# A change to a kernel

A Trainium2 kernel in raw Bass. Each change is traced through the code before it is run; then its result is given, and at the end why.

## The inputs

From the reference program:

~~~python
D_MODEL = 1024
BATCH = 1
SEQ = 256
DEPTH = 2
MEM_LEN = 256
EPS = 1e-6
D_FF = 2816
CONV_WIDTH = 3
CONV_CH = D_MODEL // 2
SWA_HEADS = 8
SWA_KV_HEADS = 2
SWA_HEAD_DIM = 64
WINDOW = 128
MOBA_HEADS = 8
MOBA_KV_HEADS = 4
MOBA_HEAD_DIM = D_MODEL // MOBA_HEADS
MOBA_BLOCK = 256
MOBA_TOPK = 3
MOBA_Q_CHUNK = 16
REL_BUCKETS = 32
REL_MAX_DIST = 128
REL_HEADS = SWA_HEADS
XA_HEADS = 4
XA_HEAD_DIM = 128
XA_W = XA_HEADS * XA_HEAD_DIM
N_EVEN = (DEPTH + 1) // 2
N_ODD = DEPTH // 2
SWA_Q_W = SWA_HEADS * SWA_HEAD_DIM
SWA_KV_W = SWA_KV_HEADS * SWA_HEAD_DIM
EVEN_IN = 3 * CONV_CH + SWA_Q_W + 2 * SWA_KV_W
EVEN_MIX = CONV_CH + SWA_Q_W
MOBA_Q_W = MOBA_HEADS * MOBA_HEAD_DIM
MOBA_KV_W = MOBA_KV_HEADS * MOBA_HEAD_DIM
ODD_IN = MOBA_Q_W + 2 * MOBA_KV_W
DEPTH_2 = 1
CHUNK = 64
D_PLE = 256
D_CONV = 512
CONV_WIDTH_2 = 31
N_HEADS_GLA = 4
D_GLA_K = 256
D_GLA_V = 512
HEAD_K = D_GLA_K // N_HEADS_GLA
HEAD_V = D_GLA_V // N_HEADS_GLA
GATE_RANK = 16
GATE_TAU = 16.0
def setup_inputs(seed=0):
    out = dict(first_inputs(seed))
    for name, value in second_inputs(seed + 1).items():
        if name != "x":
            out[name + "_2"] = value
    return out
def setup_inputs(seed=0):
    import zlib
    import numpy as np
    out = dict(_drawn_inputs(seed))
    spreads = {}
    factors = {'ffn1_norm': 3.516,
     'ev_sinks': 4.247,
     'xa_norm': 8.0,
     'mem_norm': 8.0,
     'ffn2_norm': 5.214,
     'conv_b_2': 3.878,
     'conv_ln_g_2': 3.096,
     'conv_ln_b_2': 8.0,
     'gate_b_2': 3.905,
     'gla_norm_2': 3.432,
     'ffn2_norm_2': 3.567,
     'ple_norm_2': 7.155}
    for name, (base, spread) in spreads.items():
        noise = np.random.default_rng([zlib.crc32(name.encode()), seed]).standard_normal(out[name].shape)
        drawn = base * np.exp(spread * noise) if base else spread * noise
        out[name] = __import__('jax').numpy.asarray(drawn.astype(out[name].dtype))
    for name, factor in factors.items():
        out[name] = (out[name] * factor).astype(out[name].dtype)
    return out
~~~

## The kernel

This version passes the check below. Parts that the changes do not touch are left out, as marked.

~~~python
from contextlib import ExitStack
import numpy as np
import concourse.bass as bass
from concourse import mybir
P = 128
T = 256
NT = T // P
D = 1024
KD = D // P
FF = 2816
# ... lines 11 to 20 stand in the diff
RAW = 3
SPL = 6
LEAD = SPL - 1
# ... lines 24 to 34 left out
AX = mybir.AxisListType
VECTORS, COL_OF, _at = [], {}, 0
# ... lines 37 to 42 left out
    COL_OF[_name] = _at
# ... lines 44 to 59 left out
    def next(self, name, n=1):
        self.seen[name] += n
        self.eng.wait_ge(self.sems[name], self.seen[name])
    def skip(self, name, n):
        self.seen[name] += n
def build(nc, a, out):
    units = []
    def col_unit(w, c0):
        units.append((COLS, w.rearrange("(k p) f -> p k f", p=P)[:, :, c0:c0 + UC]))
# ... lines 69 to 82 left out
    def cols_of(w, c0, n):
        for c in range(c0, c0 + n, UC):
            col_unit(w, c)
# ... lines 86 to 88 left out
    for l in range(2):
        ffn(a["ffn1_w_gate"][l], a["ffn1_w_up"][l], a["ffn1_w_down"][l])
        if l == 0:
            w = a["ev_w_in"][0]
# ... lines 93 to 100 stand in the diff
            cols_of(a["xa_w_q"][l], 0, 512)
# ... lines 102 to 110 stand in the diff
    ffn(w[:, 0:FF], w[:, FF:2 * FF], a["ffn1_w_out_2"][0])
# ... lines 112 to 127 left out
    for u, (kind, _) in enumerate(units):
        in_slot[u % RAW] += 32 if kind == PAIRED else 16
        landed.append(in_slot[u % RAW])
    with ExitStack() as ctx:
# ... lines 132 to 139 left out
        yT_hi = sb("yT_hi", [P, KD, T], F32R)
        yT_lo = sb("yT_lo", [P, KD, T], F32R)
# ... lines 142 to 146 left out
        bias = sb("bias", [P, 8, T])
# ... lines 148 to 152 left out
        scale_row = sb("scale_row", [P, T])
        small = sb("small", [P, 256])
# ... lines 155 to 157 left out
        spread = sb("spread", [8, 384])
# ... lines 159 to 164 stand in the diff
        sink, neg_sink = small[:, 8:16], small[:, 16:24]
        neg_max, top = small[:, 24:48], small[:, 48:72]
# ... lines 167 to 175 left out
        probT = arena[:, 3072:6144].rearrange("p (g c) -> p g c", c=512)
# ... lines 177 to 180 left out
        q_sb = arena[:, 6144:8192].rearrange("p (h t) -> p h t", t=T)
        k_sb = arena[:, 8192:9216].rearrange("p (h t) -> p h t", t=T)
        v_sb = arena[:, 9216:10240].rearrange("p (t d) -> p t d", t=NT)
        mem_k = arena[:, 10240:11264].rearrange("p (h t) -> p h t", t=T)
        mem_v = arena[:, 11264:12288].rearrange("p (t d) -> p t d", t=NT)
        col_rows = arena[:, 2176:2432].rearrange("p (a c) -> p a c", a=2)
        swa_k, swa_v = k_sb[:, 0, :], arena[:, 9216:9472].rearrange("p (t d) -> p t d", t=NT)
        conv_c = arena[:, 7168:8192].rearrange("p (n c) -> p n c", n=2)
        conv_u = arena[:, 8448:8960]
        conv_v = arena[:, 9472:9988].rearrange("p (n c) -> p n c", n=2)
# ... lines 191 to 223 left out
        names = """vectors_loaded first_gains_loaded first_gains_psum x_loaded x1_loaded first_half_loaded mem_loaded table_loaded sinks_loaded gain_loaded rank_loaded
            p_loaded gla_gain_loaded spread_stored spread_shifted bias_loaded out_stored
            pool_const spread_ready bias_masked gla_const rank_zero tap_diags
            vectors_psum cols_ready
# ... lines 228 to 234 stand in the diff
        sem = {n: ctx.enter_context(nc.semaphore(n)) for n in names}
        raw_ready = [ctx.enter_context(nc.semaphore(f"raw_ready{i}")) for i in range(RAW)]
# ... lines 237 to 242 stand in the diff
            hi, lo = w_hi[:, v % SPL, :], w_lo[:, v % SPL, :]
            if kind == ROWS:
                return slot[:, (v % 2) * HALF:(v % 2 + 1) * HALF], hi, lo
            if kind == COLS:
                src = slot.rearrange("p (k f) -> p k f", k=KD)[:, :, (v % 2) * P:(v % 2 + 1) * P]
                return src, *(m.rearrange("p (k f) -> p k f", k=KD) for m in (hi, lo))
            if kind == PAIRED:
                src = slot.rearrange("p (h k i d) -> p i k h d", k=KD, h=2, i=2)[:, v % 2]
# ... lines 251 to 319 left out
        def _(pool):
# ... lines 321 to 343 left out
            pool.dma_start(bias[:, :, :], by_distance).then_inc(sem["bias_loaded"], 16)
            pool.wait_ge(sem["bias_loaded"], 16)
            pool.affine_select(out=bias[:, :, :], in_=bias[:, :, :], compare_op=ALU.is_gt, fill=MASKED, base=0,
# ... lines 347 to 353 stand in the diff
            pool.wait_ge(sem["max_ready"], 6)
            pool.dma_start(bias[:, :, :], by_distance).then_inc(sem["bias_loaded"], 16)
            pool.wait_ge(sem["half_done"], 2 * ffns[3][0])
# ... lines 357 to 371 left out
            for tile in range(DVE_TILES, 4):
                hi, lo = (memT_hi, memT_lo) if tile == 2 else (yT_hi, yT_lo)
                for m, first, n in ((hi, 0, 16), (lo, 16, CONV_TAPS - 16)):
                    m = m[:, :, :].rearrange("p k t -> p (k t)").bitcast(F32)
                    with pool.Fori(0, n) as j:
# ... lines 377 to 383 stand in the diff
                pool.tensor_tensor(m, m, scale_row[:, None, :].to_broadcast([P, 2, T]), ALU.mult)\
                    .then_inc(sem["scaled"], 1)
        N_GLA_CONST = 5 + 2 + 3
        @block.scalar
        def _(act):
            c = Counter(act, sem)
            v_next = [0]
            def split(i=None, v=None):
# ... lines 392 to 397 left out
                elif v % 2 == 0 or v == 1:
                    need = landed[v // 2]
                    act.wait_ge(raw_ready[slot], need if i is None else need + 16 * LOOP_HALVES // 2 // RAW * i)
                if v >= SPL:
                    need = v - SPL + 1
                    act.wait_ge(sem["half_done"], need if i is None else need + LOOP_HALVES * i)
# ... lines 404 to 407 left out
            def splits(n):
                for _ in range(n):
                    split()
# ... lines 411 to 430 left out
            def norm(gain, loaded=False):
                if loaded:
                    xT_his(gain, xT_hi)
                    mean_square(0)
                    mean_square(1)
                    return
                c.next("residual", 2)
                mean_square(0)
                xT_his(gain, xT_hi, ks=range(4))
                c.next("residual", 2)
                mean_square(1)
                xT_his(gain, xT_hi, ks=range(4, KD))
                split()
# ... lines 444 to 450 left out
                    act.wait_ge(sem["half_done"], plus(g_half + 2, LOOP_HALVES))
                    act.activation(gate_part[:, :, :], bank[:, 0:2, T:2 * T], ACT.Copy).then_inc(sem["gate_part_ready"], 1)
                def up_low():
                    act.wait_ge(sem["half_done"], plus(g_half + 4, LOOP_HALVES))
# ... lines 455 to 501 left out
            def evac(n, dst, b, func=ACT.Copy, src=None):
                act.wait_ge(sem["half_done"], n)
                src = bank[:, b, :] if src is None else src
                act.activation(dst, src, func).then_inc(sem["nat_sb"], 1)
            def evac_nat(n, dst, b, func=ACT.Copy):
                act.wait_ge(sem["half_done"], n)
                for t in range(NT):
                    last = act.activation(dst[:, t, :], halves(bank[:, b, :])[:, t, :], func, scale=rstd[:, t:t + 1])
# ... lines 510 to 523 stand in the diff
                        last = act.activation(sink_e[:, 4 * g:4 * g + nh], sink_in[:, 4 * g:4 * g + nh], ACT.Exp)
                    last.then_inc(sem["exp_ready"], 1)
                    yield g
            def probT_copies(groups, which):
# ... lines 528 to 534 stand in the diff
                    c.next("out_psum")
                    d, s = dst(n)
                    act.activation(d, s, ACT.Copy).then_inc(sem["y_hi_ready"], 1)
# ... lines 538 to 545 left out
            splits(LEAD - 1)
            memory_squares()
# ... lines 548 to 565 stand in the diff
            splits(2)
            next(soft)
            act.wait_ge(sem["conv_v_ready"], 1)
# ... lines 569 to 573 left out
            next(soft)
# ... lines 575 to 630 stand in the diff
# ... lines 631 to 642 left out
            act.activation(g_l, g_l, ACT.Exp).then_inc(sem["act_step"], 1)
            c.next("act_step")
            act.activation(g_l, g_l, ACT.Ln, bias=1.0).then_inc(sem["act_step"], 1)
# ... lines 646 to 658 left out
                act.wait_ge(sem["proj_sb"], PROJ_BEFORE_2 + 4 + n)
                m = sig_b[:, 2 * n:2 * n + 2, :]
                act.activation(m, m, ACT.Sigmoid).then_inc(sem["nat_sb"], 1)
# ... lines 662 to 692 left out
                act.activation(yT_hi[:, pair, :], conv_acc[:, pair, :], ACT.Copy).then_inc(sem["y_hi_ready"], 1)
# ... lines 694 to 716 left out
            act.wait_ge(sem["half_done"], n_half)
# ... lines 718 to 728 left out
        def _(dve):
            c = Counter(dve, sem)
            v_next = [0]
            def link(ins, name="dve_step"):
                ins.then_inc(sem[name], 1)
                c.next(name)
            def split(i=None, v=None):
                v = v_next[0] if v is None else v
                if v >= n_half:
                    return
                dve.wait_ge(sem["hi_ready"], v + 1 if i is None else v + 1 + LOOP_HALVES * i)
                src, hi, lo = raw_half(v)
                dve.tensor_tensor(lo, src, hi.bitcast(F32), ALU.subtract).then_inc(sem["lo_ready"], 1)
                if i is None:
                    v_next[0] += 1
            def splits(n):
                for _ in range(n):
                    split()
# ... lines 747 to 763 left out
            def xT_los(gain, hi, lo, by_bank=False, ks=range(KD)):
                for k in ks:
                    if by_bank:
                        if k % 2 == 0:
                            c.next("xT_hi_ready")
                        src = bank[:, 4 + k // 2, (k % 2) * T:(k % 2 + 1) * T]
                    else:
                        c.next("xT_hi_ready")
                        src = bank[:, k, 0:T]
                    last = dve.scalar_tensor_tensor(lo[:, k, :], src, gain_of(gain, k),
# ... lines 774 to 780 stand in the diff
                    xT_los(gain, xT_hi, xT_lo, ks=range(4))
                    dve.wait_ge(sem["half_done"], n_done)
                    residual_part(1, 1, scale)
# ... lines 784 to 791 stand in the diff
                last.then_inc(sem["diag_ready"], 1)
# ... lines 793 to 804 left out
            def scale_copy(b):
                c.next("scale_psum")
                link(dve.tensor_copy(scale_row[:, :], bank[:, b, 0:T]), "scale_ready")
            def scaled(n, dst, b):
                dve.wait_ge(sem["half_done"], n)
                dve.tensor_tensor(dst, halves(bank[:, b, :]), scale_row[:, None, :].to_broadcast([P, 2, T]), ALU.mult)\
                    .then_inc(sem["proj_sb"], 1)
# ... lines 812 to 877 left out
            def ffn(late=False):
# ... lines 879 to 892 left out
# ... lines 893 to 918 stand in the diff
                for g, (t, heads, nk) in enumerate(groups):
                    c.next("exp_ready")
# ... lines 921 to 928 left out
                    last.then_inc(sem["probs_ready"], 1)
                    yield g
            def probT_copies(groups, which):
# ... lines 932 to 938 stand in the diff
                    lo, src, hi = dst(n)
                    dve.tensor_tensor(lo, src, hi.bitcast(F32), ALU.subtract).then_inc(sem["y_lo_ready"], 1)
# ... lines 941 to 952 left out
# ... lines 953 to 962 stand in the diff
            dve.wait_ge(sem["sinks_loaded"], 16)
# ... lines 964 to 984 stand in the diff
                    ch = 2 * n + i
                    link(dve.tensor_scalar(y[:, i, :], conv_v[:, i, 0:T], cols[:, w + ch:w + ch + 1], None, ALU.mult))
                    for j in (1, 2):
# ... lines 988 to 997 stand in the diff
            next(norms)
# ... lines 999 to 1001 left out
            next(norms)
            splits(2)
# ... lines 1004 to 1012 stand in the diff
                    .then_inc(sem["conv_ready"], 1)
# ... lines 1014 to 1059 stand in the diff
            splits(2)
# ... lines 1061 to 1065 left out
            splits(2)
# ... lines 1067 to 1087 stand in the diff
            dve.wait_ge(sem["half_done"], v + 2)
            dve.tensor_tensor(rank_x[:, :], bank[:, 0, 0:T], scale_row[:, :], ALU.mult).then_inc(sem["proj_sb"], 1)
# ... lines 1090 to 1111 left out
            dve.wait_ge(sem["proj_sb"], P1 + 3)
# ... lines 1113 to 1124 left out
                dve.wait_ge(sem["nat_sb"], NAT_BEFORE_2 + 2 + 2 * n)
                dve.wait_ge(sem["scaled"], 6 + n + 1)
# ... lines 1127 to 1165 left out
            dve.wait_ge(sem["nat_sb"], NAT_BEFORE_2 + 8)
# ... lines 1167 to 1194 left out
            y_lo(2, lambda n: (yT_lo[:, pairs[n], :], conv_acc[:, pairs[n], :], yT_hi[:, pairs[n], :]))
# ... lines 1196 to 1201 stand in the diff
            dve.wait_ge(sem["gain_loaded"], 32)
            dve.wait_ge(sem["half_done"], n_half - 4)
# ... lines 1204 to 1246 left out
        def _(pe):
# ... lines 1248 to 1260 left out
            X, Y, MEM, HID = (xT_hi, xT_lo), (yT_hi, yT_lo), (memT_hi, memT_lo), (hid_hi, hid_lo)
# ... lines 1262 to 1277 left out
                    last.then_inc(sem["half_done"], 1)
            def two_units(before_last=None):
                vs = [take() for _ in range(4)]
                opening(vs, lambda n, k: products(bank[:, n // 2, (n % 2) * T:(n % 2 + 1) * T], w_cols(vs[n], k),
                                                  xk(X, k), n % 2 == 0 and k == 0, k == KD - 1, shared=True), before_last)
# ... lines 1283 to 1286 left out
                last.then_inc(sem["half_done"], 1)
# ... lines 1288 to 1301 left out
                last.then_inc(sem["half_done"], 1)
# ... lines 1303 to 1308 left out
                last.then_inc(sem["half_done"], 1)
            def take():
                v_next[0] += 1
                return v_next[0] - 1
            def col_unit(b, xs):
                for f in range(2):
                    transposed(take(), bank[:, b, f * T:(f + 1) * T], xs)
            def nat_unit(b, xs):
                v = take()
                split_ready(take(), None)
                slot = v % SPL
                for t in range(NT):
                    for k in range(KD):
                        last = products(bank[:, b, t * UC:(t + 1) * UC], tuple(m[:, k, t * P:(t + 1) * P] for m in xs),
                                        tuple(m[:, slot:slot + 2, k * P:(k + 1) * P] for m in (w_hi, w_lo)),
                                        k == 0, k == KD - 1)
                last.then_inc(sem["half_done"], 2)
            def row_half(v, out_of, ys, tile, start, stop, i=None):
                split_ready(v, i)
                for t in range(NT):
                    for n in range(2):
                        last = products(out_of(t, n), tuple(m[:, tile, t * P:(t + 1) * P] for m in ys),
                                        w_cols(v, n, 512), start, stop)
                last.then_inc(sem["half_done"], 1)
# ... lines 1333 to 1348 left out
                            last.then_inc(sem["half_done"], 1)
# ... lines 1350 to 1363 left out
            def row_units(n_tiles, ys):
                for tile in range(n_tiles - 2):
                    row_half(take(), d_bank, ys, tile, tile == 0, False)
                last_rows(take(), ys, n_tiles - 2)
                take()
            def scale_broadcast(b):
                c.next("diag_ready")
                pe.matmul(bank[:, b, 0:T], unit_sq[:, :], diag[:, :, :].rearrange("p t i -> p (t i)"), start=True,
                          stop=True).then_inc(sem["scale_psum"], 1)
            n_ffn = [0]
            def ffn(late=False, first_up=None, loaded=False):
# ... lines 1375 to 1419 left out
                if n_ffn[0] == 1:
# ... lines 1421 to 1439 stand in the diff
                        for kb in range(nk // P):
# ... lines 1441 to 1447 stand in the diff
                pe.wait_ge(sem["vectors_loaded"], 16 * (len(VECTORS) - 2))
# ... lines 1449 to 1454 left out
            def memory():
                c.next("mem_normed", 2)
                pe.wait_ge(sem["scale_ready"], 1)
# ... lines 1458 to 1469 left out
                last.then_inc(sem["out_psum"], 1)
# ... lines 1471 to 1477 left out
                x_transposes(t, range(KD))
# ... lines 1479 to 1547 stand in the diff
            q_v = (take(), take())
            def rank_half(n, first_wait):
# ... lines 1550 to 1554 left out
                last.then_inc(sem["half_done"], 1)
# ... lines 1556 to 1566 left out
            q_part(0, range(4, KD)).then_inc(sem["half_done"], 1)
            q_part(1, range(4, KD)).then_inc(sem["half_done"], 1)
# ... lines 1569 to 1637 left out
            last.then_inc(sem["out_psum"], 1)
# ... lines 1639 to 1646 left out
                    last.then_inc(sem["out_psum"], 1)
# ... lines 1648 to 1678 left out
                last.then_inc(sem["half_done"], 1)
# ... lines 1680 to 1692 left out
                            last.then_inc(sem["half_done"], 1)
# ... lines 1694 to 1709 left out
~~~

## The check

Each version is built for the chip and then run in the instruction-level simulator with its race detector on. The run must end, and the outputs must be finite and agree with the reference within bounds. A version can fail by a data race, a semaphore race, a deadlock, NaN or inf, wrong values, a read of memory that it has not written, or a refusal by the build. The simulator fills memory that was never written with NaN and refuses most reads of bytes that still belong to an earlier tile.

## Change 1, to the kernel above

~~~diff
--- before.py
+++ after.py
@@ -11,10 +11,12 @@
 UC = 256
 NJ = FF // UC
 HALF = 1024
-SWA_GROUPS = [(0, [0, 1, 2, 3], 128), (0, [4, 5, 6, 7], 128)] + [(1, [h, h + 1], 256) for h in (0, 2, 4, 6)]
+SWA_GROUPS = [g for h in (0, 4)
+              for g in ((0, [h, h + 1, h + 2, h + 3], 128), (1, [h, h + 1], 256), (1, [h + 2, h + 3], 256))]
 MOBA_GROUPS = SWA_GROUPS
-XA_GROUPS = [(t, [h, h + 1], 256) for t in range(2) for h in (0, 2)]
-PROJ_BEFORE_2 = 3 + 2 + 6 + 2
+XA_GROUPS = [(t, [h, h + 1], 256) for h in (0, 2) for t in range(2)]
+XA_BANK = 2
+PROJ_BEFORE_2 = 1 + 2
 NAT_BEFORE_2 = 7 + 4 + 2 + 4
 ACC_BEFORE_PLE = 3 * 11
 ROOT_SCALE = 0.5 * 0.375 ** 3
@@ -93,8 +95,9 @@
             pairs = w[:, 1536:2048].rearrange("(k p) (h c) -> p k h c", p=P, h=2)
             for i in range(2):
                 units.append((PAIRED, pairs[:, :, :, i * P:(i + 1) * P]))
-            col_unit(w, 2048)
-            for c in (512, 1024, 768, 1280, 0, 256):
+            for c in (512, 1024, 2048):
+                col_unit(w, c)
+            for c in (768, 1280, 0, 256):
                 col_unit(w, c)
             for r in (512, 768, 0, 256):
                 row_unit(a["ev_w_out"][0], r)
@@ -102,9 +105,10 @@
             cols_of(a["xa_w_kv"][l], 0, 1024)
         else:
             cols_of(a["od_w_in"][0], 0, 2048)
-            cols_of(a["xa_w_kv"][l], 0, 1024)
+            cols_of(a["xa_w_kv"][l], 0, 512)
             rows_of(a["od_w_out"][0])
             cols_of(a["xa_w_q"][l], 0, 512)
+            cols_of(a["xa_w_kv"][l], 512, 512)
         rows_of(a["xa_w_o"][l])
         ffn(a["ffn2_w_gate"][l], a["ffn2_w_up"][l], a["ffn2_w_down"][l])
     w = a["ffn1_w_in_2"][0]
@@ -159,6 +163,7 @@
         bank = ctx.enter_context(nc.psum_tensor("bank", [P, 8, 512], F32))
         mean_sq, rstd = small[:, 0:2], small[:, 2:4]
         both_gains = small[:, 212:220]
+        q_scale = small[:, 246:248]
         final_sq, final_rstd, final_tmp = small[:, 232:237], small[:, 238:240], small[:, 240:246]
         first_rstd = small[:, 228:230]
         mem_sq, mem_rstd = small[:, 208:210], small[:, 210:212]
@@ -228,7 +233,7 @@
             hi_ready lo_ready half_done
             residual mean_sq mem_normed diag_ready scale_psum scale_ready scaled xT_psum xT_hi_ready xT_lo_ready acc_ready
             gate_part_ready up_part_ready gate_summed up_summed gate_scaled up_scaled act_gate_ready hidden_ready hidden_hi_ready hidden_lo_ready
-            proj_sb nat_sb scores max_ready exp_ready probs_ready probT_psum probT_even probT_odd
+            q_ready proj_sb nat_sb scores max_ready exp_ready probs_ready probT_psum probT_even probT_odd
             out_psum y_hi_ready y_lo_ready conv_v_ready conv_ready conv_tap dve_step act_step
             rank_psum decays gla_operands gla_scores score_ready kv_psum states_ready ln_ready
             k_nat_psum k_nat_ready glu_ready conv_psum conv_evac o_square gated mean_psum var_in var_psum gate_ready gate_added with_gain final_sq_ready final_rstd_ready act_result dve_result""".split()
@@ -237,6 +242,8 @@
         block = ctx.enter_context(nc.Block())
         def d_bank(t, n):
             return bank[:, 4 + 2 * t + n, :]
+        def y_bank(t, half):
+            return t if half else 4 + t
         def raw_half(v):
             kind = units[v // 2][0]
             slot = raw[:, (v // 2) % RAW, :]
@@ -347,7 +354,7 @@
                                pattern=[[0, 8], [1, T]], channel_multiplier=-1).then_inc(sem["bias_masked"], 1)
             pool.wait_ge(sem["scale_ready"], 2)
             for n, m in enumerate((conv_c[:, 0, :], conv_u, conv_c[:, 1, :], conv_u, conv_b[:, 0, :], conv_b[:, 1, :])):
-                pool.wait_ge(sem["nat_sb"], 2 + n)
+                pool.wait_ge(sem["nat_sb"], (1, 2, 4, 5, 6, 7)[n])
                 m = m.rearrange("p (s t) -> p s t", s=2)
                 pool.tensor_tensor(m, m, scale_row[:, None, :].to_broadcast([P, 2, T]), ALU.mult)\
                     .then_inc(sem["scaled"], 1)
@@ -377,7 +384,7 @@
                         tap = cols[:, bass.ds(4 * j + (COL_OF["conv_w_2"] + 4 * first + tile), 1)]
                         pool.tensor_tensor(m[:, bass.ds(j * P, P)], ident[:, :], tap.to_broadcast([P, P]), ALU.mult)\
                             .then_inc(sem["tap_diags"], 1)
-            pool.wait_ge(sem["scale_ready"], 10)
+            pool.wait_ge(sem["scale_ready"], 8)
             for n in range(2):
                 pool.wait_ge(sem["nat_sb"], NAT_BEFORE_2 + 1 + 2 * n)
                 m = glu[:, 2 * n:2 * n + 2, PAD:PAD + T]
@@ -510,14 +517,18 @@
                 last.then_inc(sem["nat_sb"], 1)
             def halves(m):
                 return m.rearrange("p (s t) -> p s t", s=2)
-            def softmax_exp(groups, sinks, scale=1.0, from_psum=False):
+            def evac_q(n, b):
+                act.wait_ge(sem["half_done"], n)
+                act.activation(q_sb[:, 2 * b:2 * b + 2, :], halves(bank[:, b, :]), ACT.Copy).then_inc(sem["q_ready"], 1)
+            def softmax_exp(groups, sinks, from_psum=False):
                 for g, (t, heads, nk) in enumerate(groups):
                     c.next("max_ready")
                     for n in range(len(heads)):
                         m = 4 * g + n
                         dst = prob[:, g, n * nk:(n + 1) * nk]
-                        src = bank[:, g, n * nk:(n + 1) * nk] if from_psum else dst
-                        last = act.activation(dst, src, ACT.Exp, bias=neg_max[:, m:m + 1], scale=scale,
+                        src = bank[:, XA_BANK + g, n * nk:(n + 1) * nk] if from_psum else dst
+                        last = act.activation(dst, src, ACT.Exp, bias=neg_max[:, m:m + 1],
+                                              scale=q_scale[:, t:t + 1] if from_psum else 1.0,
                                               accum_out=den[:, m:m + 1])
                     if sinks:
                         nh = len(heads)
@@ -528,7 +539,7 @@
                 for g in range(len(groups)):
                     c.next("probT_psum")
                     if g % 2 == which:
-                        act.activation(probT[:, g, :], bank[:, (len(groups) + g) % 8, :], ACT.Copy)\
+                        act.activation(probT[:, g, :], bank[:, (6 + g) % 8, :], ACT.Copy)\
                             .then_inc(sem["probT_even"], 1)
             def y_hi(n_banks, dst):
                 for n in range(n_banks):
@@ -548,18 +559,21 @@
             ffn()
             norm(COL_OF["mix"])
             v = v_next[0] - LEAD
-            splits(4)
-            act.wait_ge(sem["half_done"], v + 6)
+            splits(3)
+            evac_q(v + 2, 0)
+            splits(2)
+            evac_q(v + 4, 1)
+            splits(2)
+            evac(v + 6, conv_c[:, 0, :], 6)
+            splits(2)
+            evac(v + 8, conv_u, 7)
+            splits(2)
+            act.wait_ge(sem["half_done"], v + 10)
             for t in range(NT):
                 last = act.activation(swa_v[:, t, :], bank[:, 3, t * P:(t + 1) * P], ACT.Copy,
                                       scale=rstd[:, t:t + 1])
             last.then_inc(sem["nat_sb"], 1)
-            splits(2)
             soft = softmax_exp(SWA_GROUPS, True)
-            evac(v + 8, conv_c[:, 0, :], 6)
-            splits(2)
-            evac(v + 10, conv_u, 7)
-            splits(2)
             next(soft)
             next(soft)
             evac(v + 12, conv_c[:, 1, :], 6)
@@ -575,56 +589,63 @@
             next(soft)
             evac(v + 18, conv_b[:, 1, :], 7)
             probT_copies(SWA_GROUPS, 0)
-            y_hi(2, lambda n: (yT_hi[:, 4:8, n * P:(n + 1) * P], bank[:, 4 + n, :].rearrange("p (i q) -> p i q", i=4)))
+            y_hi(4, lambda n: (yT_hi[:, 4 + 2 * (n // 2):6 + 2 * (n // 2), (n % 2) * P:(n % 2 + 1) * P],
+                               bank[:, y_bank(n % 2, n // 2), 0:T].rearrange("p (i q) -> p i q", i=2)))
             splits(2)
             for n in range(2):
                 act.wait_ge(sem["conv_ready"], n + 1)
                 act.activation(yT_hi[:, 2 * n:2 * n + 2, :], halves(conv_y[:, n, :]), ACT.Copy).then_inc(sem["y_hi_ready"], 1)
-            splits(7)
-            def cross(l, kv):
+            splits(6)
+            def cross(l):
                 norm(COL_OF["xa"] + KD * l)
                 v = v_next[0] - LEAD
+                splits(3)
+                evac_q(v + 2, 0)
+                splits(2)
+                evac_q(v + 4, 1)
+                if l == 0:
+                    for n in range(2):
+                        evac(v + 6 + 2 * n, mem_k[:, 2 * n:2 * n + 2, :], 4 + n, src=halves(bank[:, 4 + n, :]))
+                        splits(2)
+                    v += 4
+                for _ in softmax_exp(XA_GROUPS, False, from_psum=True):
+                    pass
+                for n in range(2):
+                    evac(v + 6 + 2 * n, mem_v[:, :, n * T:(n + 1) * T], 6 + n, src=halves(bank[:, 6 + n, :]))
+                    if n == 0:
+                        splits(2)
+                probT_copies(XA_GROUPS, 0)
+                y_hi(2, lambda n: (yT_hi[:, 2 * n:2 * n + 2, :], halves(bank[:, XA_BANK + n, :])))
                 splits(4)
-                soft = softmax_exp(XA_GROUPS, False, 128.0 ** -0.5, from_psum=True)
-                if kv:
-                    mem_kv(4, lambda n: [next(soft) for _ in range(4 if n == 1 else 0)], (0, 1, 2))
-                else:
-                    for _ in soft:
-                        pass
-                probT_copies(XA_GROUPS, 0)
-                y_hi(2, lambda n: (yT_hi[:, 0:4, n * P:(n + 1) * P], bank[:, n, :].rearrange("p (i q) -> p i q", i=4)))
-                splits(5 if kv else 3)
-            def mem_kv(b0, between, split_after):
-                v = v_next[0] - LEAD
-                for n in range(4):
-                    b = b0 + n % 2 if b0 == 6 else b0 + n
-                    if n < 2:
-                        evac(v + 2 + 2 * n, mem_k[:, 2 * n:2 * n + 2, :], b, src=halves(bank[:, b, :]))
-                    else:
-                        evac(v + 2 + 2 * n, mem_v[:, :, (n - 2) * T:(n - 1) * T], b, src=halves(bank[:, b, :]))
-                    if n in split_after:
-                        splits(2)
-                    between(n)
-            cross(0, True)
+            cross(0)
             norm(COL_OF["ffn2"])
             ffn()
             norm(COL_OF["ffn1"] + KD)
             ffn()
             norm(COL_OF["mix"] + KD)
             v = v_next[0] - LEAD
-            splits(12)
+            splits(1)
+            for n in range(4):
+                splits(2)
+                evac_q(v + 2 + 2 * n, n)
+            splits(4)
+            soft = softmax_exp(MOBA_GROUPS, False)
             for n in range(2):
+                next(soft)
                 evac_nat(v + 14 + 2 * n, v_sb[:, :, n * T:(n + 1) * T], 6 + n)
                 splits(2)
-            soft = softmax_exp(MOBA_GROUPS, False)
-            mem_kv(6, lambda n: next(soft), (0, 1, 2))
+            next(soft)
+            evac(v + 18, mem_k[:, 0:2, :], 6, src=halves(bank[:, 6, :]))
+            splits(2)
+            next(soft)
+            evac(v + 20, mem_k[:, 2:4, :], 7, src=halves(bank[:, 7, :]))
             for _ in soft:
                 pass
             probT_copies(MOBA_GROUPS, 0)
-            y_hi(4, lambda n: (yT_hi[:, 4 * (n % 2):4 * (n % 2) + 4, (n // 2) * P:(n // 2 + 1) * P],
-                               bank[:, 4 + n, :].rearrange("p (i q) -> p i q", i=4)))
-            splits(9)
-            cross(1, False)
+            y_hi(4, lambda n: (yT_hi[:, 4 * (n // 2):4 * (n // 2) + 4, (n % 2) * P:(n % 2 + 1) * P],
+                               bank[:, y_bank(n % 2, n // 2), :].rearrange("p (i q) -> p i q", i=4)))
+            splits(8)
+            cross(1)
             norm(COL_OF["ffn2"] + KD)
             ffn()
             def second_squares():
@@ -774,7 +795,7 @@
                                                     hi[:, k, :].bitcast(F32), ALU.mult, ALU.subtract)
                     if not by_bank or k % 2:
                         last.then_inc(sem["xT_lo_ready"], 1)
-            def norm(gain, loaded=False, scale=None, n_done=None):
+            def norm(gain, loaded=False, scale=None, n_done=None, q_factor=None):
                 if loaded:
                     xT_los(gain, xT_hi, xT_lo)
                 else:
@@ -784,8 +805,8 @@
                     xT_los(gain, xT_hi, xT_lo, ks=range(4, KD))
                     split()
                 rstd_of_both()
-                if gain != "both":
-                    diagonal()
+                if q_factor is not None:
+                    link(dve.tensor_scalar(q_scale, rstd, q_factor, None, ALU.mult))
             def diagonal():
                 for t in range(NT):
                     last = dve.tensor_scalar(diag[:, t, :], ident[:, :], rstd[:, t:t + 1], None, ALU.mult)
@@ -893,26 +914,29 @@
                 return f.v0 + FFN_HALVES
             def halves(m):
                 return m.rearrange("p (s t) -> p s t", s=2)
-            def logits(groups, sinks, scale, biased):
+            def logits(groups, sinks, biased):
                 for g, (t, heads, nk) in enumerate(groups):
                     c.next("scores")
                     nh = len(heads)
                     m = slice(4 * g, 4 * g + nh)
                     if biased:
                         dst = prob[:, g, :].rearrange("p (h k) -> p h k", k=nk)
-                        link(dve.scalar_tensor_tensor(dst, bank[:, g, :].rearrange("p (h k) -> p h k", k=nk), scale,
+                        link(dve.scalar_tensor_tensor(dst, bank[:, g, :].rearrange("p (h k) -> p h k", k=nk),
+                                                      q_scale[:, t:t + 1],
                                                       bias[:, heads[0]:heads[0] + nh, T - nk:T], ALU.mult, ALU.add))
                         link(dve.tensor_reduce(top[:, m], dst, AX.X, ALU.max))
                     else:
-                        link(dve.tensor_reduce(top[:, m], bank[:, g, :].rearrange("p (h k) -> p h k", k=nk), AX.X,
-                                               ALU.max))
+                        link(dve.tensor_reduce(top[:, m], bank[:, XA_BANK + g, :].rearrange("p (h k) -> p h k", k=nk),
+                                               AX.X, ALU.max))
                     if sinks:
                         link(dve.scalar_tensor_tensor(neg_max[:, m], top[:, m], -1.0,
                                                       neg_sink[:, heads[0]:heads[0] + nh], ALU.mult, ALU.min))
                         dve.tensor_tensor(sink_in[:, m], sink[:, heads[0]:heads[0] + nh], neg_max[:, m], ALU.add)\
                             .then_inc(sem["max_ready"], 1)
+                    elif biased:
+                        dve.tensor_scalar(neg_max[:, m], top[:, m], -1.0, None, ALU.mult).then_inc(sem["max_ready"], 1)
                     else:
-                        dve.tensor_scalar(neg_max[:, m], top[:, m], -1.0 if biased else -scale, None, ALU.mult)\
+                        dve.tensor_scalar(neg_max[:, m], top[:, m], q_scale[:, t:t + 1], -1.0, ALU.mult, ALU.mult)\
                             .then_inc(sem["max_ready"], 1)
                     yield g
             def normalise(groups, sinks):
@@ -932,7 +956,7 @@
                 for g in range(len(groups)):
                     c.next("probT_psum")
                     if g % 2 == which:
-                        dve.tensor_copy(probT[:, g, :], bank[:, (len(groups) + g) % 8, :]).then_inc(sem["probT_odd"], 1)
+                        dve.tensor_copy(probT[:, g, :], bank[:, (6 + g) % 8, :]).then_inc(sem["probT_odd"], 1)
             def y_lo(n_banks, dst):
                 for n in range(n_banks):
                     c.next("y_hi_ready")
@@ -953,10 +977,12 @@
             link(dve.tensor_copy(cols[:, 0:FIRST_COLS], bank[:, 7, T:T + FIRST_COLS]), "cols_ready")
             split()
             norm(COL_OF["ffn1"], loaded=True)
+            diagonal()
             splits(LEAD - 1)
             memory_scale()
             end = ffn()
-            norm(COL_OF["mix"], scale=0.5, n_done=end)
+            norm(COL_OF["mix"], scale=0.5, n_done=end, q_factor=0.125)
+            diagonal()
             v = v_next[0] - LEAD
             for n in range(2):
                 link(dve.memset(conv_v[:, n, 0:2], 0.0))
@@ -964,21 +990,12 @@
             link(dve.tensor_scalar(neg_sink, sink, -1.0, None, ALU.mult))
             split()
             scale_copy(5)
-            scaled(v + 2, q_sb[:, 0:2, :], 0)
-            split()
-            scaled(v + 4, q_sb[:, 2:4, :], 1)
-            splits(2)
-            dve.wait_ge(sem["half_done"], v + 6)
-            dve.tensor_tensor(swa_k, bank[:, 2, 0:T], scale_row[:, :], ALU.mult).then_inc(sem["proj_sb"], 1)
-            splits(2)
-            dve.wait_ge(sem["bias_masked"], 1)
-            soft = logits(SWA_GROUPS, True, 0.125, True)
-            norms = normalise(SWA_GROUPS, True)
-            def conv(n):
+            splits(8)
+            def conv_product(n):
                 dve.wait_ge(sem["scaled"], 2 * n + 2)
-                dve.tensor_tensor(conv_v[:, :, 2:2 + T], halves(conv_c[:, n, :]), halves(conv_u), ALU.mult)\
-                    .then_inc(sem["conv_v_ready"], 1)
-                c.next("conv_v_ready")
+                link(dve.tensor_tensor(conv_v[:, :, 2:2 + T], halves(conv_c[:, n, :]), halves(conv_u), ALU.mult),
+                     "conv_v_ready")
+            def conv_taps(n):
                 y = halves(conv_y[:, n, :])
                 w = COL_OF["conv_w"]
                 for i in range(2):
@@ -988,10 +1005,16 @@
                         wj = w + 4 * j + ch
                         link(dve.scalar_tensor_tensor(y[:, i, :], conv_v[:, i, j:j + T], cols[:, wj:wj + 1],
                                                       y[:, i, :], ALU.mult, ALU.add))
-            splits(4)
-            next(soft)
-            next(soft)
-            conv(0)
+            conv_product(0)
+            dve.wait_ge(sem["half_done"], v + 9)
+            dve.tensor_tensor(swa_k, bank[:, 2, 0:T], scale_row[:, :], ALU.mult).then_inc(sem["proj_sb"], 1)
+            splits(2)
+            conv_taps(0)
+            dve.wait_ge(sem["bias_masked"], 1)
+            soft = logits(SWA_GROUPS, True, True)
+            norms = normalise(SWA_GROUPS, True)
+            next(soft)
+            next(soft)
             next(soft)
             splits(2)
             next(soft)
@@ -1004,9 +1027,11 @@
             for _ in norms:
                 pass
             probT_copies(SWA_GROUPS, 1)
-            y_lo(2, lambda n: (yT_lo[:, 4:8, n * P:(n + 1) * P], bank[:, 4 + n, :].rearrange("p (i q) -> p i q", i=4),
-                               yT_hi[:, 4:8, n * P:(n + 1) * P]))
-            conv(1)
+            y_lo(4, lambda n: (yT_lo[:, 4 + 2 * (n // 2):6 + 2 * (n // 2), (n % 2) * P:(n % 2 + 1) * P],
+                               bank[:, y_bank(n % 2, n // 2), 0:T].rearrange("p (i q) -> p i q", i=2),
+                               yT_hi[:, 4 + 2 * (n // 2):6 + 2 * (n // 2), (n % 2) * P:(n % 2 + 1) * P]))
+            conv_product(1)
+            conv_taps(1)
             for n in range(2):
                 dve.wait_ge(sem["scaled"], 5 + n)
                 dve.tensor_tensor(conv_y[:, n, :], conv_y[:, n, :], conv_b[:, n, :], ALU.mult)\
@@ -1014,46 +1039,43 @@
             split()
             y_lo(2, lambda n: (yT_lo[:, 2 * n:2 * n + 2, :], halves(conv_y[:, n, :]), yT_hi[:, 2 * n:2 * n + 2, :]))
             v = v_next[0] - LEAD
-            splits(8)
+            splits(7)
             add_residual(1.0)
-            end = v + 9
-            def cross(l, kv, end):
-                norm(COL_OF["xa"] + KD * l, scale=1.0, n_done=end)
-                v = v_next[0] - LEAD
-                scale_copy(7)
-                for n in range(2):
-                    scaled(v + 2 + 2 * n, q_sb[:, 2 * n:2 * n + 2, :], n)
-                    splits(2)
-                if kv:
-                    splits(4)
-                for _ in logits(XA_GROUPS, False, 128.0 ** -0.5, False):
+            end = v + 8
+            def cross(l, end):
+                norm(COL_OF["xa"] + KD * l, scale=1.0, n_done=end, q_factor=128.0 ** -0.5)
+                splits(6 if l == 0 else 2)
+                for _ in logits(XA_GROUPS, False, False):
                     pass
+                splits(2)
                 for _ in normalise(XA_GROUPS, False):
                     pass
-                if kv:
-                    splits(2)
+                splits(3)
                 probT_copies(XA_GROUPS, 1)
-                y_lo(2, lambda n: (yT_lo[:, 0:4, n * P:(n + 1) * P], bank[:, n, :].rearrange("p (i q) -> p i q", i=4),
-                                   yT_hi[:, 0:4, n * P:(n + 1) * P]))
+                y_lo(2, lambda n: (yT_lo[:, 2 * n:2 * n + 2, :], halves(bank[:, XA_BANK + n, :]),
+                                   yT_hi[:, 2 * n:2 * n + 2, :]))
                 v = v_next[0] - LEAD
-                rest = 6 if kv else 4
-                splits(rest - 1)
+                splits(4)
                 add_residual(1.0)
-                return v + rest
-            end = cross(0, True, end)
+                return v + 5
+            end = cross(0, end)
             norm(COL_OF["ffn2"], scale=1.0, n_done=end)
+            diagonal()
             end = ffn()
             norm(COL_OF["ffn1"] + KD, scale=0.5, n_done=end)
+            diagonal()
             end = ffn()
-            norm(COL_OF["mix"] + KD, scale=0.5, n_done=end)
+            norm(COL_OF["mix"] + KD, scale=0.5, n_done=end, q_factor=128.0 ** -0.5)
+            diagonal()
             v = v_next[0] - LEAD
+            splits(3)
             scale_copy(7)
-            for n in range(6):
-                scaled(v + 2 + 2 * n, q_sb[:, 2 * n:2 * n + 2, :] if n < 4 else k_sb[:, 2 * n - 8:2 * n - 6, :], n)
-                splits(2)
-            splits(4)
+            splits(5)
+            for n in range(2):
+                scaled(v + 10 + 2 * n, k_sb[:, 2 * n:2 * n + 2, :], 4 + n)
+                splits(2 if n == 0 else 1)
             dve.wait_ge(sem["bias_loaded"], 32)
-            soft = logits(MOBA_GROUPS, False, 128.0 ** -0.5, True)
+            soft = logits(MOBA_GROUPS, False, True)
             norms = normalise(MOBA_GROUPS, False)
             next(soft)
             next(soft)
@@ -1067,21 +1089,24 @@
             next(soft)
             next(norms)
             next(soft)
+            splits(2)
             for _ in norms:
                 pass
             probT_copies(MOBA_GROUPS, 1)
-            y_lo(4, lambda n: (yT_lo[:, 4 * (n % 2):4 * (n % 2) + 4, (n // 2) * P:(n // 2 + 1) * P],
-                               bank[:, 4 + n, :].rearrange("p (i q) -> p i q", i=4),
-                               yT_hi[:, 4 * (n % 2):4 * (n % 2) + 4, (n // 2) * P:(n // 2 + 1) * P]))
+            y_lo(4, lambda n: (yT_lo[:, 4 * (n // 2):4 * (n // 2) + 4, (n % 2) * P:(n % 2 + 1) * P],
+                               bank[:, y_bank(n % 2, n // 2), :].rearrange("p (i q) -> p i q", i=4),
+                               yT_hi[:, 4 * (n // 2):4 * (n // 2) + 4, (n % 2) * P:(n % 2 + 1) * P]))
             v = v_next[0] - LEAD
-            splits(9)
+            splits(8)
             add_residual(1.0)
-            end = cross(1, False, v + 10)
+            end = cross(1, v + 9)
             norm(COL_OF["ffn2"] + KD, scale=1.0, n_done=end)
+            diagonal()
             end = ffn()
             norm("both", scale=0.5, n_done=end)
             end = ffn(late=True)
             norm(COL_OF["mix_2"], scale=0.5, n_done=end)
+            diagonal()
             v = v_next[0] - LEAD
             split()
             scale_copy(7)
@@ -1196,6 +1221,7 @@
             splits(4)
             add_residual(1.0)
             norm(COL_OF["ffn2_2"], scale=1.0, n_done=v + 8)
+            diagonal()
             end = ffn()
             norm(COL_OF["ple_2"], scale=0.5, n_done=end)
             splits(10)
@@ -1421,19 +1447,20 @@
                     vectors()
                 down(NJ - 1, v0 + FFN_HALVES - 2)
                 v_next[0] = v0 + FFN_HALVES
-            def score_groups(groups, q_of, k_of):
-                for g, (t, heads, nk) in enumerate(groups):
+            def score_groups(groups, q_of, k_of, which=None, b0=0):
+                for g in range(len(groups)) if which is None else which:
+                    t, heads, nk = groups[g]
                     for n, h in enumerate(heads):
-                        last = pe.matmul(bank[:, g, n * nk:(n + 1) * nk], q_of(h, t), k_of(h, nk), start=True, stop=True)
+                        last = pe.matmul(bank[:, b0 + g, n * nk:(n + 1) * nk], q_of(h, t), k_of(h, nk), start=True, stop=True)
                     last.then_inc(sem["scores"], 1)
             def transpose_probs(groups):
                 for g, (t, heads, nk) in enumerate(groups):
                     c.next("probs_ready")
                     for blk in range(4):
-                        last = pe.transpose(bank[:, (len(groups) + g) % 8, blk * P:(blk + 1) * P],
+                        last = pe.transpose(bank[:, (6 + g) % 8, blk * P:(blk + 1) * P],
                                             prob[:, g, blk * P:(blk + 1) * P], ident[:, :])
                     last.then_inc(sem["probT_psum"], 1)
-            def values(groups, v_of, out_of, last_head):
+            def values(groups, v_of, out_of, last_of):
                 for g, (t, heads, nk) in enumerate(groups):
                     c.next("probT_odd" if g % 2 else "probT_even")
                     for n, h in enumerate(heads):
@@ -1441,7 +1468,7 @@
                             blk = n * (nk // P) + kb
                             last = pe.matmul(out_of(h, t), v_of(h, kb), probT[:, g, blk * P:(blk + 1) * P],
                                              start=kb == 0, stop=kb == nk // P - 1)
-                        if h in last_head:
+                        if (t, h) in last_of:
                             last.then_inc(sem["out_psum"], 1)
             def vectors():
                 pe.wait_ge(sem["up_summed"], NJ)
@@ -1479,69 +1506,90 @@
             ffn(loaded=True)
             two_units()
             scale_broadcast(5)
+            col_unit(6, X)
+            col_unit(7, X)
             transposed(take(), bank[:, 2, 0:T], X)
             natural(take(), bank[:, 3, 0:T].rearrange("p (t f) -> p t f", t=NT), X)
-            col_unit(6, X)
-            col_unit(7, X)
-            c.next("proj_sb", 3)
-            c.next("nat_sb", 1)
+            c.next("q_ready", 2)
+            c.next("proj_sb")
+            c.next("nat_sb", 3)
             score_groups(SWA_GROUPS,
                          lambda h, t: q_sb[64 * (h // 4):64 * (h // 4) + 64, h % 4, t * P:(t + 1) * P],
                          lambda h, nk: swa_k[64 * (h // 4):64 * (h // 4) + 64, 0:nk])
-            for b in (6, 7, 6, 7):
+            col_unit(6, X)
+            col_unit(7, X)
+            for b in (6, 7):
                 c.next("nat_sb")
                 col_unit(b, X)
             c.next("nat_sb", 2)
+            head_ends = ((0, 3), (1, 3), (0, 7), (1, 7))
             transpose_probs(SWA_GROUPS)
             values(SWA_GROUPS, lambda h, kb: swa_v[:, kb, 64 * (h // 4):64 * (h // 4) + 64],
-                   lambda h, t: bank[64 * (h % 2):64 * (h % 2) + 64, 4 + t, (h // 2) * P:(h // 2 + 1) * P], (7,))
-            c.next("y_lo_ready", 2)
-            for tile in (4, 5, 6, 7):
+                   lambda h, t: bank[64 * (h % 2):64 * (h % 2) + 64, y_bank(t, h // 4),
+                                     (h % 4 // 2) * P:(h % 4 // 2 + 1) * P], head_ends)
+            for tile in (4, 6):
+                c.next("y_lo_ready", 2)
                 row_half(take(), d_bank, Y, tile, tile == 4, False)
+                row_half(take(), d_bank, Y, tile + 1, False, False)
             c.next("y_lo_ready", 2)
             for tile in (0, 1):
                 row_half(take(), d_bank, Y, tile, False, False)
             last_rows(take(), Y, 2)
             take()
-            def cross(kv):
-                two_units(lambda: scale_broadcast(7))
-                if kv:
+            def cross(l):
+                two_units()
+                if l == 0:
                     for b in (4, 5):
                         col_unit(b, MEM)
                     c.next("nat_sb", 2)
-                c.next("proj_sb", 2)
-                score_groups(XA_GROUPS, lambda h, t: q_sb[:, h, t * P:(t + 1) * P], lambda h, nk: mem_k[:, h, :])
-                if kv:
-                    for b in (6, 7):
-                        nat_unit(b, MEM)
-                    c.next("nat_sb", 2)
+                for which in ((0, 1), (2, 3)):
+                    c.next("q_ready")
+                    score_groups(XA_GROUPS, lambda h, t: q_sb[:, h, t * P:(t + 1) * P], lambda h, nk: mem_k[:, h, :],
+                                 which, XA_BANK)
+                for b in (6, 7):
+                    nat_unit(b, MEM)
+                c.next("nat_sb", 2)
                 transpose_probs(XA_GROUPS)
                 values(XA_GROUPS, lambda h, kb: mem_v[:, kb, h * P:(h + 1) * P],
-                       lambda h, t: bank[:, t, h * P:(h + 1) * P], (3,))
-                c.next("y_lo_ready", 2)
-                row_units(4, Y)
-            cross(True)
+                       lambda h, t: bank[:, XA_BANK + h // 2, (h % 2) * T + t * P:(h % 2) * T + (t + 1) * P],
+                       ((1, 1), (1, 3)))
+                c.next("y_lo_ready")
+                for tile in (0, 1):
+                    row_half(take(), d_bank, Y, tile, tile == 0, False)
+                c.next("y_lo_ready")
+                last_rows(take(), Y, 2)
+                take()
+            cross(0)
             ffn()
             ffn()
-            two_units(lambda: scale_broadcast(7))
-            for b in range(2, 6):
+            two_units()
+            col_unit(2, X)
+            scale_broadcast(7)
+            for b in (3, 4, 5):
                 col_unit(b, X)
+            for which in ((0, 1, 2), (3, 4, 5)):
+                c.next("q_ready", 3 if which[0] == 0 else 1)
+                c.next("proj_sb")
+                score_groups(MOBA_GROUPS, lambda h, t: q_sb[:, h, t * P:(t + 1) * P],
+                             lambda h, nk: k_sb[:, h // 2, 0:nk], which)
             for b in (6, 7):
                 nat_unit(b, X)
-            c.next("proj_sb", 6)
-            c.next("nat_sb", 2)
-            score_groups(MOBA_GROUPS, lambda h, t: q_sb[:, h, t * P:(t + 1) * P], lambda h, nk: k_sb[:, h // 2, 0:nk])
-            for n, b in enumerate((6, 7, 6, 7)):
-                if n >= 2:
-                    c.next("nat_sb")
-                (col_unit if n < 2 else nat_unit)(b, MEM)
+            for b in (6, 7):
+                c.next("nat_sb")
+                col_unit(b, MEM)
             c.next("nat_sb", 2)
             transpose_probs(MOBA_GROUPS)
             values(MOBA_GROUPS, lambda h, kb: v_sb[:, kb, (h // 2) * P:(h // 2 + 1) * P],
-                   lambda h, t: bank[:, 4 + 2 * t + h // 4, (h % 4) * P:(h % 4 + 1) * P], (3, 7))
-            c.next("y_lo_ready", 4)
-            row_units(8, Y)
-            cross(False)
+                   lambda h, t: bank[:, y_bank(t, h // 4), (h % 4) * P:(h % 4 + 1) * P], head_ends)
+            c.next("y_lo_ready", 2)
+            for tile in range(4):
+                row_half(take(), d_bank, Y, tile, tile == 0, False)
+            c.next("y_lo_ready", 2)
+            for tile in (4, 5):
+                row_half(take(), d_bank, Y, tile, False, False)
+            last_rows(take(), Y, 6)
+            take()
+            cross(1)
             ffn()
             ffn(late=True)
             rank_v = (take(), take())
~~~

### Trace

1. Hunks in order.
- Constants: group order becomes (t0,h0-3),(t1,h0-1),(t1,h2-3),(t0,h4-7),(t1,h4-5),(t1,h6-7). `XA_GROUPS` goes head-pair first. `XA_BANK` = 2 and `PROJ_BEFORE_2` = 3.
- Units: the k/v unit 2048 moves after 512 and 1024. In layer 1, the mem_v weights move after `xa_w_q`.
- New names: `q_scale` (small 246:248), `q_ready` and `y_bank`.
- Pool: the `nat_sb` targets change, and `scale_ready` 10 becomes 8.
- ACT: `evac_q`, exp with a scale operand, new PSUM banks and new split counts.
- DVE: `diagonal()` becomes explicit, `q_scale` is written, logits use it, and the conv is divided.
- PE: score subsets, transposes to `(6+g)%8`, outputs by `y_bank`, and a new unit order.

2. New operands. `q_scale` is written by `link(dve.tensor_scalar(q_scale, rstd, q_factor, ...))` in the mix, xa and mix+KD norms, before any logits. ACT reads it after `c.next("max_ready")`, which DVE raises later. The DVE [P,1] scalar is fp32, and ScalarE accepts pointer scale and bias together. Columns 246:248 clear the printed 240:246; other names in `small` are left out. The score row is the query, so `q_scale[:, t:t+1]` is the right per-partition factor. The factors 0.125 and 128**-0.5 match the old ones. For cross attention, `neg_max` = -top*q_scale pairs with exp scale q_scale. The factor is positive, so taking the maximum first is valid.

3. Unit order and `nat_sb` in SWA, from first half v. Halves v..v+3 are q, v+4..5 conv_c0 (bank 6), v+6..7 conv_u (bank 7), v+8 k (bank 2), v+9 the values (bank 3). ACT waits v+6, v+8, v+10 and DVE waits v+9, all matching. `nat_sb` runs conv_c0=1, conv_u=2, swa_v=3, conv_c1=4, conv_u=5, conv_b=6,7. Pool's (1,2,4,5,6,7) therefore names each operand correctly. PE waits for 3, reuses 6 and 7, then waits 4, 5 and 7. The second conv_u write remains behind `act.wait_ge(sem["conv_v_ready"], 1)`.

4. Could SWA splits deadlock? After norm, v_next = v+5 and split w waits half_done w-5. ACT: splits(3) reaches v+7 (needs v+2), then `evac_q`; v+9 needs v+4; v+11 needs v+6; v+13 needs v+8; v+15 needs v+10. PE needs only already split halves for each. DVE: split v+5, `scale_copy(5)`, then v+6..v+13, always behind an ACT split that can proceed. `conv_product(0)` needs scaled 2, hence nat_sb 2 and scale_ready 2; both precede it. The initial splits rise 10 to 11 on both engines, and the final ones fall by one. No cycle.

5. SWA banks. Scores fill 0..5 after q_ready 2 (banks 0,1), proj_sb 1 (bank 2, and bank 5 through the earlier scale copy) and nat_sb 3 (bank 3). Transposes use 6,7,0,1,2,3. g=2 overwrites bank 0 after its probabilities are ready, hence after DVE read group 0. Values: g0 goes to bank 4, g1 and g2 to 5, g3 to 0, g4 and g5 to 1. Is bank 0 still being copied at g3? `probT_even` for g2 was awaited, so that ACT read is over. For bank 1, the wait for g3's `probT_odd` closes the same question.

6. SWA outputs. `head_ends` fires at g0, g2, g3, g5, and `y_hi` reads 4,5,0,1 in that order. Head h lies at partition 64*(h%2), column (h%4//2)*128, matching tiles 4+2*(n//2). Rows 512 and 768 supply tiles 4..7. The first `row_half` writes 4..7 after two y_lo, so banks 4 and 5 are read; 6 and 7 were freed by the probT copies. y_lo total is 4+2, and PE waits 2+2+2. Those counts agree.

7. Cross, l=0. Halves: q 4, mem_k 4, mem_v 4, rows 4, total 16. ACT: 1+3+2+4+2+4 = 16; DVE: 1+6+2+3+4 = 16. DVE's six splits need hi v+11, which ACT makes before exp. Its next two need v+13, also before exp. PE's second `nat_unit` uses v+10 and v+11; v+11 comes after logits but before normalise. The last of the three, v+15, needs half_done v+10, met by the first `nat_unit`. l=1: ACT 1+3+2+2+4 = 12 and DVE 1+2+2+3+4 = 12, for 12 halves. `return v + 5` gives 16 and 12.

8. Cross banks. Scores use 2..5; q_ready 1 covers heads 0,1 and banks 2,3 held only consumed transposes; mem_k's banks 4,5 were awaited by nat_sb. Transposes use 6,7,0,1 after mem_v and q evacuation. Values write 2 (g0,g1) and 3 (g2,g3) after exp read both. `((1,1),(1,3))` gives one increment per bank, and tiles 0,1 start after one y_lo. Is memT still intact for the later mem_v in l=1? Pool's tap writes stand behind `half_done, 2 * ffns[3][0]`, the ffn after cross(1).

9. MOBA. Halves: q 8, k 4, v 4, mem_k 4, rows 8, total 28; ACT has 1+1+8+4+4+2+8 = 28. DVE prints 1+3+5+3+2+8 = 22. The old total of 32 less 1+16+9 leaves six in the retained middle, giving 28. DVE reaches v+7 before `scale_copy(7)`, so `col_unit(2)` (v+4, v+5) can run and the broadcast follows. k arrives at v+10 and v+12, matching `scaled`. Groups 0..2 use banks 0..2 after q_ready 3 and the first k pair. Groups 3..5 use banks 3..5 after q_ready 4 and the second pair. ACT's exp 4 needs mem_k half v+17, covered by a middle DVE split. Part of that middle is left out.

10. MOBA outputs: heads 0..3 land in banks 4 and 5, heads 4..7 in 0 and 1. Tiles 0..3 follow two y_lo and tiles 4..7 follow two more. Freed banks are as in step 5.

11. Totals. proj_sb 1+0+2+0 = 3. nat_sb 7+4+4+2 = 17 equals 7+4+2+4. q_ready 2+2+4+2 is consumed equally. Each cross loses one diagonal, one broadcast and one scale copy, so 10-2 = 8. "both" had no diagonal before either. ple_2 now has none: is one awaited? DVE's printed lines after it go to splits(10) and the residual waits with no scale copy; PE's lines there are left out.

12. rstd for `swa_v` and `v_sb` on ACT: PE waited diag_ready before the half_done values ACT waits for, so the write is ordered. Cross no longer reads rstd on ACT. ACT's q_sb write follows PE's new half_done, after its older reads.

13. Ranking: no printed line gives a fault. The riskiest new access is g3's value product into bank 0, closed by the earlier `probT_even` wait for g2. Unseen PLE lines and constants are the residual risk. The forecast is that it will pass.

Verdict before the run: it passes the check (chance of passing: 80 in 100).

### Result

The version passed the check. It also gave the right result on a Trainium2 chip.

## Why change 1 passed

A near version failed with a data race:

~~~text
PsumBankConflict: PSUM bank conflict (core 0): PE WRITE(bank) and the earlier Activation READ(bank) both use PSUM bank 5, partitions 0-31, and nothing orders them: the earlier instruction is Activation instruction #203 and engine PE is only synchronized with Activation instructions through #202.
Prior Instruction I-1174 : ACT Activation wait:S[out_psum]>=3 out=[dt.float32r@yT_hi_set+1536:[[2048, 128], [256, 2], [1, 128]]] in=[dt.float32@bank_set+2560:[[4096, 128], [1, 256]], 0, 1, 0] func=ActivationFunctionType.Copy  update:S[y_hi_ready]++1
[cut]
~~~

From that version to this one (the hunks that bear on the fault; 3 others are left out):

~~~diff
--- before.py
+++ after.py
@@ -243,4 +243,6 @@
         def d_bank(t, n):
             return bank[:, 4 + 2 * t + n, :]
+        def y_bank(t, half):
+            return t if half else 4 + t
         def raw_half(v):
             kind = units[v // 2][0]
@@ -589,5 +591,5 @@
             probT_copies(SWA_GROUPS, 0)
             y_hi(4, lambda n: (yT_hi[:, 4 + 2 * (n // 2):6 + 2 * (n // 2), (n % 2) * P:(n % 2 + 1) * P],
-                               bank[:, 4 + 2 * (n % 2) + n // 2, 0:T].rearrange("p (i q) -> p i q", i=2)))
+                               bank[:, y_bank(n % 2, n // 2), 0:T].rearrange("p (i q) -> p i q", i=2)))
             splits(2)
             for n in range(2):
@@ -1027,5 +1029,5 @@
             probT_copies(SWA_GROUPS, 1)
             y_lo(4, lambda n: (yT_lo[:, 4 + 2 * (n // 2):6 + 2 * (n // 2), (n % 2) * P:(n % 2 + 1) * P],
-                               bank[:, 4 + 2 * (n % 2) + n // 2, 0:T].rearrange("p (i q) -> p i q", i=2),
+                               bank[:, y_bank(n % 2, n // 2), 0:T].rearrange("p (i q) -> p i q", i=2),
                                yT_hi[:, 4 + 2 * (n // 2):6 + 2 * (n // 2), (n % 2) * P:(n % 2 + 1) * P]))
             conv_product(1)
@@ -1524,5 +1526,5 @@
             transpose_probs(SWA_GROUPS)
             values(SWA_GROUPS, lambda h, kb: swa_v[:, kb, 64 * (h // 4):64 * (h // 4) + 64],
-                   lambda h, t: bank[64 * (h % 2):64 * (h % 2) + 64, 4 + 2 * t + h // 4,
+                   lambda h, t: bank[64 * (h % 2):64 * (h % 2) + 64, y_bank(t, h // 4),
                                      (h % 4 // 2) * P:(h % 4 // 2 + 1) * P], head_ends)
             for tile in (4, 6):
~~~

The place where this could most easily break is the early start of the SWA output projection. PE runs `c.next("y_lo_ready", 2)` and then `row_half(take(), d_bank, Y, tile, tile == 4, False)`, which writes banks 4 to 7. At that point only two of the four head outputs are sure to have been copied.

What keeps it right is `return t if half else 4 + t`. Heads 0 to 3 land in banks 4 and 5, which the two awaited copies have read. Heads 4 to 7 land in banks 0 and 1, which `d_bank` never writes.

The near version used `4 + 2 * t + h // 4`, so the third output (t = 0, heads 4 to 7) lay in bank 5. Its message fits: `bank_set+2560` is 5*512, `yT_hi_set+1536` is tile 6, and the read waits `out_psum` >= 3. PE was synchronised only through #202, likely the second output copy, while #203 is the third. The writer is likely the first `row_half`; the message names only a PE write to bank 5.

The rule comes from the message: two engines' accesses to one bank and partitions must be ordered. The PSUM page agrees for bank and quadrant, and reports a collision error and wrong data on the chip. The near version on a chip: not run.

The trace in hindsight. The forecast was right. Step 6 decided it: `y_hi` reads 4, 5, 0, 1 and the first `row_half` writes 4..7 after two y_lo. That is the hazard the near version hit. Step 13 instead ranks g3's product into bank 0 as riskiest; that access is sound, as step 5 shows.

Step 12 is false in "Cross no longer reads rstd on ACT": the removed cross code shows no ACT read of `rstd` either (`evac` without scale, exp scale 128.0 ** -0.5). The new one reads `q_scale`, derived from it and ordered by `max_ready`.

The split and semaphore totals recount correctly. Step 8 rested on the left-out definition of `ffns`, step 9 on the left-out middle splits, step 11 on left-out PE lines for ple_2. The pass settles these three doubts for the checked run.

To carry over. When a consumer is changed to start after only some of several PSUM outputs are copied, list the banks its first write covers and check that every output not yet awaited lies outside them.
